# A change to a kernel

A Trainium2 kernel in raw Bass. Each change is traced through the code before it is run; then its result is given, and at the end why.

## The inputs

From the reference program:

~~~python
D_MODEL = 1024
BATCH = 1
SEQ = 512
DEPTH = 2
N_MIXERS = 2
D_FF = 4 * D_MODEL
RMS_EPS = 1e-6
NEG_INF = -1e30
GDN_HEADS = D_MODEL // 128
GDN_DK = 128
GDN_DV = 128
GDN_CONV = 5
GDN_CHUNK = 64
GDN_QKV = GDN_HEADS * (2 * GDN_DK + GDN_DV)
GDN_IN = GDN_QKV + GDN_HEADS * GDN_DV + 4 * GDN_HEADS
DSWA_CONFIGS = ((128, 1), (512, 4), (2048, 16))
DSWA_HEADS_PER_GROUP = 6
DSWA_HEAD_DIM = 64
DSWA_HEADS = len(DSWA_CONFIGS) * DSWA_HEADS_PER_GROUP
DSWA_WIDTH = DSWA_HEADS * DSWA_HEAD_DIM
REL_BUCKETS = 32
REL_MAX_DIST = 1024
N_LAYERS_A = (DEPTH + 1) // 2
N_LAYERS_B = DEPTH // 2
CTX_LEN = 256
GRID_W = 64
N_EVEN = (DEPTH + 1) // 2
N_ODD = DEPTH // 2
EPS = 1e-6
D_FOURIER = D_MODEL // 2
N_FOURIER_GROUPS = 4
FOURIER_GROUP_DIM = D_FOURIER // N_FOURIER_GROUPS
D_HYENA = D_MODEL // 2
HYENA_EMB_DIM = 33
HYENA_BANDS = (HYENA_EMB_DIM - 1) // 2
HYENA_FILTER_WIDTH = 64
HYENA_TARGET = 1e-2
HYENA_FAST_DECAY_PCT = 0.3
HYENA_SLOW_DECAY_PCT = 1.5
MLA_HEADS = 16
def setup_inputs(seed=0):
    out = dict(first_inputs(seed))
    for name, value in second_inputs(seed + 1).items():
        if name != "x":
            out[name + "_2"] = value
    return out
def setup_inputs(seed=0):
    import zlib
    import numpy as np
    out = dict(_drawn_inputs(seed))
    spreads = {}
    factors = {'norm_mix': 2.884,
     'norm_final': 2.813,
     'rel_bias': 7.22,
     'gdn_norm_w': 4.082,
     'ctx_2': 14.773,
     'norm1_2': 8.0,
     'norm2_2': 55.784,
     'b_mod_2': 3.84,
     'ffn_conv_b_2': 200.0,
     'hy_conv_b_2': 30.902,
     'hy_filt_b1_2': 8.0,
     'hy_filt_b2_2': 6.175,
     'hy_filt_b3_2': 5.754,
     'hy_freq_2': 8.0,
     'mla_q_a_norm_2': 200.0,
     'mla_kv_a_norm_2': 200.0,
     'mla_q_norm_2': 200.0,
     'mla_k_norm_2': 200.0,
     'norm_mlp': 5.451}
    for name, (base, spread) in spreads.items():
        noise = np.random.default_rng([zlib.crc32(name.encode()), seed]).standard_normal(out[name].shape)
        drawn = base * np.exp(spread * noise) if base else spread * noise
        out[name] = __import__('jax').numpy.asarray(drawn.astype(out[name].dtype))
    for name, factor in factors.items():
        out[name] = (out[name] * factor).astype(out[name].dtype)
    return out
~~~

## The kernel

This version passes the check below. Parts that the changes do not touch are left out, as marked.

~~~python
from contextlib import ExitStack, contextmanager
import math
import numpy as np
import concourse.bass as bass
from concourse import mybir
F32 = mybir.dt.float32
F32R = mybir.dt.float32r
ALU = mybir.AluOpType
ACT = mybir.ActivationFunctionType
AX = mybir.AxisListType.X
P = 128
T = 512
TC = 256
D = 1024
KD = D // P
FF1 = 4096
EPS = 1e-6
NEG = -1e30
H1, DK, CONV = 8, 128, 5
CH = 128
NCH = T // CH
QKV_TILES = 3 * H1
SMALL, LEVELS = 32, 5
DSWA = ((128, 1), (512, 4), (2048, 16))
HG, E2 = 6, 64
GT = HG * E2 // P
DW_TILES = 3 * GT
BUCKETS, MAX_DIST = 32, 1024
FT = 512
FD = 2816
FDT = FD // P
HEADS, NOPE, ROPE, VD = 16, 64, 32, 64
QK = NOPE + ROPE
QR, KR = 256, 128
KT_ALL = T + TC
RING = 4
SLOT = 8 * P
SPLIT = 2
class Order:
    def __init__(self, eng, sem, turn=None, per_turn=0):
        self.eng, self.sem, self.turn, self.per_turn, self.n = eng, sem, turn, per_turn, 0
    def add(self, ins):
        self.n += 1
        return ins.then_inc(self.sem, 1)
    def wait(self):
        self.eng.wait_ge(self.sem, self.n if self.turn is None else self.turn * self.per_turn + self.n)
    def __call__(self, ins):
        self.add(ins)
        self.wait()
    def end(self):
        assert self.turn is None or self.n == self.per_turn, f"{self.n} in a turn, not {self.per_turn}"
def rounds(eng, lo, hi, step, body):
    full = (hi - lo) // step
    if full > 1:
        with eng.Fori(0, full) as i:
            for j in range(step):
                body(i * step + (lo + j), lo + j, i)
    else:
        full = 0
    for n in range(lo + full * step, hi):
        body(n, n, 0)
def tiled(eng, total, per, body):
    rounds(eng, 0, total, per, lambda n, at, turn: body(n, turn, at % per))
class Gemm:
    def __init__(self, ap, by, kt, width=P, nt=KD, whole=None):
        self.ap, self.by, self.kt, self.width, self.nt = ap, by, kt, width, nt
        self.count, self.floats = ap.shape[0], ap.shape[2]
        self.whole = self.count if whole is None else whole
        self.seven = None
        self.rows = ap.rearrange("c p w -> (c p) w")
        self.passes = KD // nt
        self.kc = KD // nt
        self.split = by != "plain"
        self.c0 = self.s0 = 0
        self.tiles = self.count
        self.per = RING
        self.next, self.ahead = None, 0
class Core:
    STAGE_SEMS = 170
    def __init__(self, nc, ctx, gemms):
        self.nc, self.ctx = nc, ctx
        self.gemms = gemms
        c = s = 0
        for g in gemms:
            g.c0, g.s0 = c, s
            c += g.count
            s += g.whole if g.split else 0
        for g, after in zip(gemms, gemms[1:]):
            if g.split and after.split:
# ... lines 90 to 96 stand in the diff
        self.ps = [ctx.enter_context(nc.psum_tensor(f"bank{i}", [P, 512], F32)) for i in range(8)]
        self.chunk_loaded = [ctx.enter_context(nc.semaphore(f"chunk_loaded{i}")) for i in range(RING)]
        self.chunk_done, self.high_ready, self.low_ready = [ctx.enter_context(nc.semaphore(n)) for n in
                                                            ("chunk_done", "high_ready", "low_ready")]
    def sb(self, name, shape, ctx=None, dtype=F32):
        return (ctx or self.ctx).enter_context(self.nc.sbuf_tensor(name, shape, dtype))
    def halves(self, name, tokens, ctx):
        return [self.sb(f"{name}_{part}", [P, KD, tokens], ctx, F32R) for part in ("high", "low")]
    @contextmanager
    def stage(self, name, *signals, joined=False):
        nc = self.nc
# ... lines 108 to 116 stand in the diff
    def stream_weights(self, sp, upto):
        end = min(self.chunks, upto + RING)
        while self.sent < end:
            c = self.sent
            g = self.gemm_of(c)
            n0 = c - g.c0
            stop = g.whole + RING if n0 < g.whole + RING < g.count else g.count
            run = min(end, g.c0 + stop) - c
            turns = run // RING if RING <= n0 < g.whole + RING else 0
            if turns >= 2:
                with sp.Fori(0, turns) as i:
                    for j in range(RING):
                        self._load(sp, g, i * RING + (n0 + j), n0 + j, i)
                self.sent += turns * RING
            else:
                self._load(sp, g, n0, n0, 0)
                self.sent += 1
    def gemm_of(self, c):
        return next(g for g in self.gemms if g.c0 <= c < g.c0 + g.count)
    def _load(self, sp, g, n, at, turn):
        c = g.c0 + at
        if c >= RING:
            before = self.gemm_of(c - RING)
            if c - RING - before.c0 >= before.whole:
                assert isinstance(turn, int)
                before.seven.wait_raw(sp, (c - RING - before.c0 - before.whole) // 2)
            elif before.split:
                sp.wait_ge(self.low_ready, turn * RING + (before.s0 + c - RING - before.c0 + 1))
            else:
                sp.wait_ge(self.chunk_done, turn * RING + (c - RING + 1))
        sp.dma_start(self.ring[:, c % RING, 0:g.floats], g.rows[bass.ts(n, P), :]) \
          .then_inc(self.chunk_loaded[c % RING], 16)
    def raw_chunk(self, eng, g, at, turn, per_turn=RING):
        c = g.c0 + at
        eng.wait_ge(self.chunk_loaded[c % RING], (turn * (per_turn // RING) + (c // RING + 1)) * 16)
        return self.ring[:, c % RING, 0:g.floats]
    def split_high(self, act, g, n, at, turn):
        if at >= SPLIT:
            act.wait_ge(self.chunk_done, n + (g.c0 - SPLIT + 1))
        raw = self.raw_chunk(act, g, at, turn)
        act.activation(self.high[:, (g.s0 + at) % SPLIT, 0:g.floats], raw, ACT.Copy).then_inc(self.high_ready, 1)
    def split_low(self, pool, g, lo=None, hi=None):
        def chunk(n, at, turn):
            slot = (g.s0 + at) % SPLIT
            pool.wait_ge(self.high_ready, n + (g.s0 + 1))
            pool.tensor_tensor(self.low[:, slot, 0:g.floats], self.ring[:, (g.c0 + at) % RING, 0:g.floats],
                               self.high[:, slot, 0:g.floats], ALU.subtract).then_inc(self.low_ready, 1)
        rounds(pool, g.ahead if lo is None else lo, g.whole if hi is None else hi, RING, chunk)
        if hi is None and g.seven is None:
            self.split_low_next(pool, g)
    def split_low_next(self, pool, g):
        if g.next:
            after = g.next
            slot = after.s0 % SPLIT
            pool.wait_ge(self.high_ready, after.s0 + 1)
            pool.tensor_tensor(self.low[:, slot, 0:after.floats], self.ring[:, after.c0 % RING, 0:after.floats],
                               self.high[:, slot, 0:after.floats], ALU.subtract).then_inc(self.low_ready, 1)
    def split_high_next(self, act, g):
        if g.next:
            act.wait_ge(self.chunk_done, g.c0 + g.count - SPLIT + 1)
            self.split_high(act, g.next, 0, 0, 0)
    def split_high_first(self, act, g, norm, begun=False):
        first = [lambda n=n: self.split_high(act, g, n, n, 0) for n in range(SPLIT + 1)]
        if g.ahead == 0 and not begun:
            first[0]()
        if norm.late:
            norm.high(act, first[1])
            norm.square(act)
            first[2]()
            if norm.single:
                self.split_high(act, g, SPLIT + 1, SPLIT + 1, 0)
            norm.root(act)
            return SPLIT + 1 + norm.single
        first[1]()
        norm.scalar(act)
        return SPLIT
    def split_high_all(self, act, g, norm, among=None, behind=None):
        done = self.split_high_first(act, g, norm)
        lo = done
        for step, cut in enumerate(among.cuts if among else ()):
            rounds(act, lo, cut + done, RING, lambda n, at, turn: self.split_high(act, g, n, at, turn))
            among.scalar(act, step)
            lo = cut + done
        rounds(act, lo, g.count, RING, lambda n, at, turn: self.split_high(act, g, n, at, turn))
        if behind:
            behind()
        self.split_high_next(act, g)
    def parts(self, pe, g, n, at, k=None):
        pe.wait_ge(self.low_ready, n + (g.s0 + 1))
        return [t[:, (g.s0 + at) % SPLIT, 0:g.floats].rearrange("p (k m) -> p k m", k=k or g.kt) for t in (self.high, self.low)]
    def plain_chunk(self, pe, g, at, turn, per_turn=RING):
        return self.raw_chunk(pe, g, at, turn, per_turn).rearrange("p (k m) -> p k m", k=g.kt)
    @staticmethod
    def product(pe, bank, w, act, start, stop):
        (wh, wl), (ah, al) = w, act
        pe.matmul(bank, wl, ah, start=start, stop=False)
        pe.matmul(bank, wh, al, start=False, stop=False)
        return pe.matmul(bank, wh, ah, start=False, stop=stop)
    def multiply_tiles(self, pe, g, streams, drained, norm, beside=None, among=None):
        def tile(n, at, turn):
            wh, wl = self.parts(pe, g, n, at)
            for s, ((high, low), banks) in enumerate(streams):
                fewer = len(streams[0][1]) - len(banks)
                if s and not fewer:
                    pass
                elif norm.behind and s == 0 and isinstance(n, int) and n == 0:
                    pe.wait_ge(norm.behind.drained, norm.behind.first_freed)
                elif isinstance(drained, tuple):
                    pe.wait_ge(drained[at % 2], turn * (g.per // 2) + (at // 2 + 1 + fewer // 2))
                else:
                    pe.wait_ge(drained, n + (1 + fewer))
                bank = banks[at % len(banks)][:, 0:high.shape[-1]]
                if isinstance(n, int) and n == 0:
                    for k in range(g.kt):
                        pe.wait_ge(norm.rounded, norm.rounded_of(s, k))
                        pe.matmul(bank, wl[:, k, :], high[:, k, :], start=k == 0, stop=False)
                        pe.matmul(bank, wh[:, k, :], high[:, k, :], start=False, stop=False)
                    for k in range(g.kt):
                        pe.wait_ge(norm.parts_ready, s * KD + k + 1)
                        last = pe.matmul(bank, wh[:, k, :], low[:, k, :], start=False, stop=k == g.kt - 1)
                    continue
                for k in range(g.kt):
                    if isinstance(n, int) and n == SPLIT and norm.late and norm.single and k == g.kt // 2:
                        norm.tensor(pe)
                    last = self.product(pe, bank, (wh[:, k, :], wl[:, k, :]), (high[:, k, :], low[:, k, :]), k == 0, k == g.kt - 1)
            last.then_inc(self.chunk_done, 1)
        if not norm.late:
            norm.tensor(pe)
        for n in range(min(RING, g.whole)):
            tile(n, n, 0)
            if n == 1 and norm.late and not norm.single:
                norm.tensor(pe)
        if beside:
            beside.tensor(pe)
        lo = RING
        for step, cut in enumerate(among.cuts if among else ()):
            rounds(pe, lo, cut, RING, tile)
            among.tensor(pe, step)
            lo = cut
        rounds(pe, lo, g.whole, RING, tile)
    def tile_sums(self, eng, g, n):
        eng.wait_ge(self.chunk_done, n + (g.c0 + 1))
PARAMS = dict(mix=16, mlp=16, final=8, conv=QKV_TILES * CONV, gdn_norm=1, dt=16, a_log=16,
# ... lines 260 to 266 left out
class Norm:
    SIGNALS = ("norm_squared", "norm_added", "norm_summed", "norm_rooted", "norm_scaled", "norm_rounded", "norm_parts", "norm_order")
    HALF = KD // 2
    late = False
    behind = None
    def __init__(self, core, streams, squares=None):
        self.core, self.streams, self.to = core, streams, squares
    def signals(self, sems):
        self.squared, self.added, self.summed, self.rooted, self.scaled, self.rounded, self.parts_ready, self.order = sems
    def square_of(self, out):
        return out if self.to is None else self.to
    def add_squares(self, order, dve, sq):
        half = self.HALF
# ... lines 280 to 292 left out
    def squares(self, act):
        HALF = self.HALF
        for x, out, n, gain, shift, parts in self.streams:
            act.activation(self.square_of(out)[:, 0:HALF, :], x[:, 0:HALF, :], ACT.Square).then_inc(self.squared, 1)
    def roots(self, act):
        for s, (x, out, n, gain, shift, parts) in enumerate(self.streams):
            self.take_root(act, s, n)
    def scalar(self, act):
        self.squares(act)
        self.roots(act)
        done = 0
        for x, out, n, gain, shift, parts in self.streams:
            for k in range(KD):
                done += 1
                if parts is None:
                    continue
                act.wait_ge(self.scaled, done)
                if shift is None:
                    act.activation(parts[0][:, k, :], out[:, k, :], ACT.Copy).then_inc(self.rounded, 1)
                else:
                    act.activation(parts[0][:, k, :], out[:, k, :], ACT.Identity, bias=shift[:, k:k + 1])
                    act.activation(out[:, k, :], out[:, k, :], ACT.Identity, bias=shift[:, k:k + 1]).then_inc(self.rounded, 1)
    def tensor(self, pe):
        for s, (x, out, n, gain, shift, parts) in enumerate(self.streams):
            self.add_partitions(pe, s, self.square_of(out), n)
    def vector(self, dve):
        order = Order(dve, self.order)
        self.sums(dve, order)
        self.scale(dve, order)
    def sums(self, dve, order):
        HALF = self.HALF
        for s, (x, out, n, gain, shift, parts) in enumerate(self.streams):
            sq = self.square_of(out)
            order(dve.tensor_tensor(sq[:, HALF:KD, :], x[:, HALF:KD, :], x[:, HALF:KD, :], ALU.mult))
            dve.wait_ge(self.squared, s + 1)
            self.add_squares(order, dve, sq)
    def scale(self, dve, order):
        core, done = self.core, 0
        def low(out, parts, k):
            dve.wait_ge(self.rounded, done)
            dve.tensor_tensor(parts[1][:, k, :], out[:, k, :], parts[0][:, k, :], ALU.subtract).then_inc(self.parts_ready, 1)
        before = None
        for s, (x, out, n, gain, shift, parts) in enumerate(self.streams):
            dve.wait_ge(self.rooted, s + 1)
            order(dve.reciprocal(core.rstd[:, s, 0:n], core.rstd[:, s, 0:n]))
            for k in range(KD):
                dve.scalar_tensor_tensor(out=out[:, k, :], in0=x[:, k, :], scalar=gain[:, k:k + 1],
                                         in1=core.rstd[:, s, 0:n], op0=ALU.mult, op1=ALU.mult).then_inc(self.scaled, 1)
                if before:
                    low(*before)
                done += 1
                before = (out, parts, k) if parts is not None else None
        if before:
            low(*before)
class LateNorm(Norm):
    late = True
    arrived = None
    behind = None
    def __init__(self, core, streams, shifts=()):
        self.core, self.streams, self.shifts = core, streams, shifts
        self.single = int(len(streams) == 1)
    def shift_parts(self, s):
        x, sq, n, gain, parts = self.streams[-1]
        return [t[:, :, n + s:n + s + 1].rearrange("p k a -> p (k a)") for t in parts]
    def rounded_of(self, s, k):
        return s * KD + (len(self.shifts) if s == len(self.streams) - 1 else 0) + k + 1
    def high(self, act, between):
        for s, (x, sq, n, gain, parts) in enumerate(self.streams):
            if s == len(self.streams) - 1:
                for y, shift in enumerate(self.shifts):
                    act.activation(self.shift_parts(y)[0], shift, ACT.Copy).then_inc(self.rounded, 1)
            for k in range(KD):
                if self.arrived:
                    act.wait_ge(self.arrived[k], 16)
                if self.behind and s == 0:
                    act.wait_ge(self.behind.drained, k + 1)
                act.activation(parts[0][:, k, 0:n], x[:, k, :], ACT.Copy, scale=gain[:, k:k + 1]).then_inc(self.rounded, 1)
                if s == 0 and k == self.HALF - 1:
                    between()
    def square(self, act):
        for x, sq, n, gain, parts in self.streams:
            for lo in (0, self.HALF):
                ins = act.activation(sq[:, lo:lo + self.HALF, :], x[:, lo:lo + self.HALF, :], ACT.Square)
            ins.then_inc(self.squared, 1)
    def root(self, act):
        for s, (x, sq, n, gain, parts) in enumerate(self.streams):
            self.take_root(act, s, n)
    def tensor(self, pe):
        for s, (x, sq, n, gain, parts) in enumerate(self.streams):
            self.add_partitions(pe, s, sq, n)
    def vector(self, dve):
        order = Order(dve, self.order)
        rounded = 0
        for s, (x, sq, n, gain, parts) in enumerate(self.streams):
            if s == len(self.streams) - 1:
                for y, shift in enumerate(self.shifts):
                    rounded += 1
                    dve.wait_ge(self.rounded, rounded)
                    high, low = self.shift_parts(y)
                    dve.tensor_tensor(low, shift, high, ALU.subtract)
            for k in range(KD):
                rounded += 1
                dve.wait_ge(self.rounded, rounded)
                dve.scalar_tensor_tensor(out=parts[1][:, k, 0:n], in0=x[:, k, :], scalar=gain[:, k:k + 1], in1=parts[0][:, k, 0:n],
                                         op0=ALU.mult, op1=ALU.subtract).then_inc(self.parts_ready, 1)
        for s, (x, sq, n, gain, parts) in enumerate(self.streams):
            dve.wait_ge(self.squared, s + 1)
            self.add_squares(order, dve, sq)
        for s, (x, sq, n, gain, parts) in enumerate(self.streams):
            dve.wait_ge(self.rooted, s + 1)
            order(dve.reciprocal(self.core.rstd[:, s, 0:n], self.core.rstd[:, s, 0:n]))
    def drain(self, dve, order, dsts, banks, columns):
        n = self.streams[-1][2]
        order.add(dve.tensor_scalar(columns, banks[-1][:, n:n + len(banks)], 1.0, None, ALU.mult))
        for s, (dst, bank) in enumerate(zip(dsts, banks)):
            tokens = self.streams[s][2]
            order.add(dve.tensor_tensor(dst, bank[:, 0:tokens], self.core.rstd[:, s, 0:tokens], ALU.mult))
        order.wait()
    DRAIN = 3
    def normed(self, dve):
        x, sq, n, gain, parts = self.streams[0]
        for k in range(KD):
            dve.scalar_tensor_tensor(out=sq[:, k, :], in0=x[:, k, :], scalar=gain[:, k:k + 1],
                                     in1=self.core.rstd[:, 0, :], op0=ALU.mult, op1=ALU.mult)
def load_beside(sp, loads, loaded):
    for dst, src in loads:
        sp.dma_start(dst[:, :] if len(dst.shape) == 2 else dst[:, :, :], src).then_inc(loaded, 16)
class RowsGemm:
    SIGNALS = ("act_high", "act_low", "summed", "drained")
    def __init__(self, core, name, g, streams, ctx, begun=0, spare=None, both=None):
        self.core, self.g, self.streams = core, g, streams
        self.nt, self.kc, self.per_pass = g.nt, g.kc, g.count // g.passes
        self.begun = begun
        self.first_freed = (g.passes - 1) * g.nt + 1
        self.starts = [sum(s[2] for s in streams[:i]) for i in range(len(streams))]
        wide = sum(tokens for _, _, tokens, _ in streams)
        assert len(streams) * self.nt <= 8 and self.per_pass >= 2
        own = both or [core.sb(f"{name}_{part}", [P, 1 if spare else 2, self.kc, wide], ctx, F32R) for part in ("high", "low")]
        self.high, self.low = [[own[x][:, 0, :, :], spare[x] if spare else own[x][:, 1, :, :]] for x in range(2)]
    def signals(self, sems):
        self.act_high, self.act_low, self.summed, self.drained = sems
    def round_high(self, act, n, at, k):
        for (src, x, tokens, gate), lo in zip(self.streams, self.starts):
            last = act.activation(self.high[at % 2][:, :, lo:lo + tokens], src(k * self.kc, self.kc), ACT.Copy)
        last.then_inc(self.act_high, 1)
    def begin_high(self, act, hidden_ready):
        for n in range(self.begun):
            act.wait_ge(hidden_ready, (n + 1) * self.kc)
            self.round_high(act, n, n, n)
    def scalar(self, act, ready=None):
        core, g = self.core, self.g
        for p in range(g.passes):
            lo = p * self.per_pass
            def chunk(n, at, turn):
                if at >= 2:
                    act.wait_ge(core.chunk_done, n + (g.c0 - 1))
                if at == 0 and not g.ahead:
                    core.split_high(act, g, n, at, turn)
                if at == 1 and self.begun:
                    act.wait_ge(core.chunk_done, g.c0)
# ... lines 453 to 462 left out
    def tensor(self, pe, freed=None, order=range(8)):
        core, g, NT, KC = self.core, self.g, self.nt, self.kc
        high, low, act_high, act_low = self.high, self.low, self.act_high, self.act_low
        for p in range(g.passes):
            def chunk(n, at, first=False, last=False):
                wh, wl = core.parts(pe, g, n, at, KC)
                if first and not p:
# ... lines 470 to 473 left out
                    for b, bank, outs, cols in sums:
                        if freed:
                            freed(pe, b)
                        for kk in range(KC):
                            pe.matmul(bank, wl[:, kk, outs], high[0][:, kk, cols], start=kk == 0, stop=False)
                            pe.matmul(bank, wh[:, kk, outs], high[0][:, kk, cols], start=False, stop=False)
# ... lines 480 to 483 left out
                    m.then_inc(core.chunk_done, 1)
                    return
                pe.wait_ge(act_low, n + 1)
                for t in range(NT):
                    if first and p:
                        pe.wait_ge(self.drained, (p - 1) * NT + t + 1)
                    for s, ((src, x, tokens, gate), lo) in enumerate(zip(self.streams, self.starts)):
                        for kk in range(KC):
                            m = core.product(pe, core.ps[s * NT + t][:, 0:tokens],
                                             [w[:, kk, t * P:(t + 1) * P] for w in (wh, wl)],
                                             [a[at % 2][:, kk, lo:lo + tokens] for a in (high, low)],
                                             first and kk == 0, last and kk == KC - 1)
                    if last and t < NT - 1:
                        m.then_inc(self.summed, 1)
                m.then_inc(core.chunk_done, 1)
            lo, hi = p * self.per_pass, (p + 1) * self.per_pass
            chunk(lo, lo, first=True)
            rounds(pe, lo + 1, hi - 1, 2, lambda n, at, turn: chunk(n, at))
            chunk(hi - 1, hi - 1, last=True)
    def take_low(self, dve, n, at):
        k = n - at // self.per_pass * self.per_pass
        dve.wait_ge(self.act_high, n + 1)
        for (src, x, tokens, gate), lo in zip(self.streams, self.starts):
            last = dve.tensor_tensor(self.low[at % 2][:, :, lo:lo + tokens], src(k * self.kc, self.kc),
                                     self.high[at % 2][:, :, lo:lo + tokens], ALU.subtract)
# ... lines 509 to 512 left out
    def vector(self, dve):
        core, g, NT = self.core, self.g, self.nt
        for p in range(g.passes):
# ... lines 516 to 519 left out
            for t in range(NT):
                if t < NT - 1:
                    dve.wait_ge(self.summed, p * (NT - 1) + t + 1)
                else:
                    dve.wait_ge(core.chunk_done, g.c0 + hi)
                for s, (src, x, tokens, gate) in enumerate(self.streams):
                    tile, bank = p * NT + t, core.ps[s * NT + t][:, 0:tokens]
                    if gate is None:
# ... lines 528 to 532 left out
def residual_gemm_stage(core, name, g, streams, joined=False):
    with ExitStack() as ctx:
        rows = RowsGemm(core, name, g, streams, ctx)
        with core.stage(name, *RowsGemm.SIGNALS, joined=joined) as (block, *sems):
            rows.signals(sems)
            @block.sync
            def _(sp):
                core.stream_weights(sp, g.c0 + g.count)
# ... lines 541 to 555 left out
def mlp_stage(core, name, up, down, gain, behind, among=None, joined=False):
    LAST = 2
    with ExitStack() as ctx:
        both = [core.sb(f"{name}_down_{part}", [P, 2, down.kc, T], ctx, F32R) for part in ("high", "low")]
# ... lines 560 to 562 left out
        norm = LateNorm(core, [(core.x, hid[:, 0:KD, :], T, gain, parts)])
        norm.behind = behind
# ... lines 565 to 567 left out
        with core.stage(name, "up_drained", "rectified", "hidden_ready", *Norm.SIGNALS, *RowsGemm.SIGNALS,
# ... lines 569 to 575 left out
            def _(sp):
                if among:
                    sp.wait_ge(behind.drained, 1)
                    among.load(sp)
                core.stream_weights(sp, up.c0 + up.count)
                core.stream_weights(sp, down.c0 + down.count)
# ... lines 582 to 619 left out
def gdn_in_stage(core, a, g, norm, parts, conv, gate_z, par, conditions, loads):
# ... lines 621 to 623 left out
    with ExitStack() as ctx:
# ... lines 625 to 628 left out
        with core.stage("gdn_in", "loaded", "params_loaded", "cond_loaded", "cond_cleared", "drained", "convolved", "silued", "dve_order", *ARRIVED,
# ... lines 630 to 633 left out
            def _(sp):
# ... lines 635 to 639 left out
                core.stream_weights(sp, g.c0 + g.count)
# ... lines 641 to 687 left out
            def _(act):
# ... lines 689 to 692 left out
                first = core.split_high_first(act, g, norm, begun=True)
                core.split_high(act, g, first, first, 0)
                AHEAD = first + 1
# ... lines 696 to 715 left out
def gdn_gates_stage(core, wab, tri, eye, gates, conv, pick):
    TILES = 2 * H1
    with ExitStack() as ctx:
# ... lines 719 to 831 left out
class ModulationRows:
# ... lines 833 to 838 left out
        self.core, self.g, self.silu, self.columns = core, g, silu, columns
# ... lines 840 to 849 left out
    def chunk(self, pe):
# ... lines 851 to 861 left out
        last.then_inc(self.core.chunk_done, 1)
# ... lines 863 to 871 left out
    def copy(self, act):
        y = self.kept
        act.wait_ge(self.core.chunk_done, self.g.c0 + (y + 1) * self.CHUNKS)
# ... lines 875 to 893 left out
def gdn_chunks_stage(core, conv, gates, gate_z, masks, g_mod, silu, mod_columns, scratch):
# ... lines 895 to 904 left out
    first = lambda d, h: 2 * h + d
    second = lambda d, h: 2 * h + 1 - d
    with ExitStack() as ctx:
        sb = lambda name, shape: core.sb("gdn_" + name, shape, ctx)
        X = core.h[:, 0:G4, :]
# ... lines 910 to 918 left out
        R, vn, vs, S = sb("R", [P, T]), sb("v_new", [P, T]), sb("v_rest", [P, T]), sb("S", [P, G4, DK])
# ... lines 920 to 926 left out
        HALF = SLOTS * SMALL
        Qm = mats(Q[:, 0:HALF])
# ... lines 929 to 941 left out
        with core.stage("gdn_chunks", *names) as (block, *sems):
# ... lines 943 to 949 left out
            def _(sp):
                core.stream_weights(sp, g_mod.c0 + g_mod.count)
            @block.tensor
            def _(pe):
# ... lines 954 to 994 left out
                def level_q(p, lv):
# ... lines 996 to 999 left out
                    for m in range(SLOTS):
                        for b in range(4):
                            last = pe.matmul(mats(LA[:, 0:HALF])[quad(b), m, :], Am[quad(b), lv % 2, m, :], Yc[quad(b), m, :], start=True, stop=True)
                    last.then_inc(q_sums, 1)
                def level_p(p, lv):
                    pe.wait_ge(x_ready, LV * p + lv)
                    pe.wait_ge(q_ready, NL * p + lv)
                    for m in range(SLOTS):
                        for b in range(4):
                            last = pe.matmul(mats(LB[:, 0:HALF])[quad(b), m, :], Xc[quad(b), m, :], Qm[quad(b), m, :], start=True, stop=True)
                    last.then_inc(p_sums, 1)
                def join_32(p):
                    Bfull = of_slots(Bts[p % 2])
                    pe.wait_ge(y_ready, LV * p + LV)
                    for s in range(SLOTS):
                        for h in range(2):
                            for d in range(2):
                                a, b, m = first(d, h), second(d, h), d * SLOTS + s
                                last = pe.matmul(slots(LA[:, 0:HALF])[quad(b), s, :], Bfull[quad(a), m, quad(b)], Yc[quad(a), s, :], start=True, stop=True)
                    last.then_inc(w5_sums, 1)
                def join_32_end(p):
                    W5 = slots(Q[:, 0:HALF])
                    pe.wait_ge(w5_ready, p + 1)
                    pe.wait_ge(x_ready, LV * p + LV)
                    for s in range(SLOTS):
                        for h in range(2):
                            for d in range(2):
                                a, b = first(d, h), second(d, h)
                                pe.matmul(slots(LB[:, 0:HALF])[quad(a), s, :], W5[quad(b), s, :], Xc[quad(b), s, :], start=True, stop=True)
                        for d in range(2):
                            b = second(d, d)
                            last = pe.matmul(slots(LA[:, HALF:2 * HALF])[quad(b), s, :], Xc[quad(b), s, :], W5[quad(b), s, :], start=True, stop=True)
# ... lines 1032 to 1199 left out
            def _(act):
# ... lines 1201 to 1221 left out
                def keep_q(p, lv):
                    act.wait_ge(q_sums, NL * p + lv)
                    act.activation(Q[:, 0:HALF], LA[:, 0:HALF], ACT.Copy).then_inc(q_ready, 1)
                def keep_join_32(p):
                    act.wait_ge(w5_sums, p + 1)
                    act.activation(Q[:, 0:HALF], LA[:, 0:HALF], ACT.Copy).then_inc(w5_ready, 1)
# ... lines 1228 to 1234 left out
                def keep_blocks_32(p):
                    act.wait_ge(x5_sums, p + 1)
                    for d, h in ((0, 0), (1, 1)):
                        a, b = first(d, h), second(d, h)
                        last = act.activation(Xfull[quad(a), of_d(d), quad(b)], slots(LB[:, 0:HALF])[quad(a), :, :], ACT.Copy, scale=-1.0)
# ... lines 1240 to 1386 left out
            def _(dve):
# ... lines 1388 to 1430 left out
                def level_up(p, lv):
                    dve.wait_ge(p_sums, NL * p + lv)
                    dve.tensor_tensor(flat(V), flat(V), LB[:, 0:HALF], ALU.subtract).then_inc(v_ready, 1)
# ... lines 1434 to 1441 left out
                def keep_blocks_32(p):
# ... lines 1443 to 1446 left out
                    for d, h in ((0, 1), (1, 0)):
                        a, b = first(d, h), second(d, h)
                        dve.tensor_scalar(Xfull[quad(a), of_d(d), quad(b)], slots(LB[:, 0:HALF])[quad(a), :, :], -1.0, None, ALU.mult)
                    for d in range(2):
                        b, lo = second(d, d), d * SMALL
                        last = dve.tensor_scalar(Yw[quad(b), :, lo:lo + SMALL], slots(LA[:, HALF:2 * HALF])[quad(b), :, :], -1.0, None, ALU.mult)
# ... lines 1453 to 1571 left out
        self.core, self.bias0, self.bias12 = core, bias0, bias12
# ... lines 1573 to 1602 left out
def copy_gemm_stage(core, name, g, norm, parts, dst, beside):
    with core.stage(name, "drained", "copied", *beside.SIGNALS, *Norm.SIGNALS) as (block, drained, copied, *sems):
# ... lines 1605 to 1607 left out
        def _(sp):
            sp.wait_ge(norm.behind.drained, 1)
            beside.load(sp)
            core.stream_weights(sp, g.c0 + g.count // 2)
            beside.store(sp)
            core.stream_weights(sp, g.c0 + g.count // 2 + RING)
            beside.lay(sp)
            core.stream_weights(sp, g.c0 + g.count)
# ... lines 1616 to 1638 left out
def windows_stage(core, qkv, bias0, bias12, maxes, sums):
# ... lines 1640 to 1660 left out
    with ExitStack() as ctx:
# ... lines 1662 to 1789 left out
def blend_stage(core, a, qkv, stats):
    names = ("loaded", "sel_ready", "reordered", "centred", "exped", "weighed", "turned", "alpha_high", "alpha_low", "spread", "blended", "dve_order")
    with ExitStack() as ctx:
# ... lines 1793 to 1795 left out
        high, low = [sb(f"alpha_{part}", [3 * HG, T], F32R) for part in ("high", "low")]
# ... lines 1797 to 1801 left out
        with core.stage("blend", *names) as (block, loaded, sel_ready, reordered, centred, exped, weighed, turned, alpha_high, alpha_low,
# ... lines 1803 to 1811 left out
            def _(act):
# ... lines 1813 to 1815 left out
                act.activation(by_residue(high[:, :]), TURNED[0:3 * HG, :].rearrange("h (r m) -> h r m", r=4), ACT.Copy).then_inc(alpha_high, 1)
            @block.tensor
            def _(pe):
# ... lines 1819 to 1831 left out
                for n in range(DW_TILES):
                    if n >= 4:
                        pe.wait_ge(blended, n - 3)
                    pe.matmul(core.ps[n % 4][:, :], sel[:, n, :], high[:, :], start=True, stop=False)
# ... lines 1836 to 1839 left out
            def _(dve):
# ... lines 1841 to 1852 left out
                dve.tensor_tensor(by_residue(low[:, :]), TURNED[0:3 * HG, :].rearrange("h (r m) -> h r m", r=4), by_residue(high[:, :]),
# ... lines 1854 to 1884 left out
BLOCKS = BOTH // P
# ... lines 1886 to 1905 left out
        self.core, self.a, self.sn, self.w4 = core, a, sn, w4
# ... lines 1907 to 1976 left out
def both_halves(dve, part, lower, mirrored, even, odd):
    first = dve.tensor_tensor(lower, odd, even, ALU.add)
    if part == 0:
        return first, dve.tensor_tensor(mirrored, even, odd, ALU.subtract)
    return first, dve.tensor_tensor(mirrored, odd, even, ALU.subtract)
def hyena_filter_stage(core, a, sn, w4, Hr, Hi, inv_sum, dft, norm, loads):
    with ExitStack() as ctx:
# ... lines 1984 to 1994 left out
        GROUP = lambda g: ((ps[0], ps[1]), (ps[2], ps[3]))[g % 2]
# ... lines 1996 to 2001 left out
        with core.stage("filter", "loads_done", *names, *Norm.SIGNALS) as (block, loads_done, *sems):
# ... lines 2003 to 2058 left out
            def _(dve):
# ... lines 2060 to 2087 left out
                for g in range(2 * len(BANDS)):
                    p, part = g // 2, g % 2
                    H = (Hr, Hi)[part]
                    dve.wait_ge(odd_ready, g + 1)
                    first, second = both_halves(dve, part, H[:, p, 0, :], H[:, p, 1, :], GROUP(g)[0][:, :], odd[:, g % 2, :])
                    second.then_inc(taken, 1)
# ... lines 2094 to 2123 left out
def mixer_in_stage(core, g, norm, parts, uh):
# ... lines 2125 to 2128 left out
    with ExitStack() as ctx:
        padded = core.sb("hy_padded", [P, 2, JOINT + 2], ctx)
        shift = core.sb("mixer_shift", [P, RING, 2], ctx)
        with core.stage("mixer_in", "drained", "dve_order", "loop_order", *Norm.SIGNALS) as (block, drained, dve_order, loop_order, *sems):
            norm.signals(sems)
            @block.sync
            def _(sp):
                core.stream_weights(sp, g.c0 + g.count)
# ... lines 2137 to 2178 left out
def mixer_middle_stage(core, a, uh, Hr, Hi, inv_sum, dft, inverse, fourier):
# ... lines 2180 to 2184 left out
    with ExitStack() as ctx:
# ... lines 2186 to 2193 left out
        GROUP = lambda g: ((ps[2], ps[3]), (ps[4], ps[5]), (ps[0], ps[1]), (ps[6], ps[7]), (ps[0], ps[1]), (ps[6], ps[7]))[g]
        HALF = lambda m: ps[2 + m % 2][:, 0:2 * P]
# ... lines 2196 to 2199 left out
        with core.stage("mixer_middle", *names) as (block, dft_loaded, channels_loaded, fourier_loaded, inverse_loaded, gated, turned, ptok_ready, spectra, odd_ready,
# ... lines 2201 to 2210 left out
            def _(pe):
# ... lines 2212 to 2226 left out
                def halves(gr):
                    for n in range(BLOCKS):
# ... lines 2229 to 2231 left out
                        pe.matmul(HALF(m), tokens(gr, n), chan[:, :], start=True, stop=True).then_inc(half_sums, 1)
# ... lines 2233 to 2283 left out
            def _(act):
# ... lines 2285 to 2289 left out
                def halves(gr):
                    for n in range(BLOCKS):
# ... lines 2292 to 2295 left out
                        act.activation(af[:, gr % 2, n, :], HALF(m), ACT.Copy).then_inc(halved, 1)
# ... lines 2297 to 2325 left out
            def _(dve):
# ... lines 2327 to 2330 left out
                for p in range(len(BANDS)):
                    if p:
                        dve.wait_ge(products, p)
                    for part in range(2):
                        g = 2 * p + part
                        dve.wait_ge(odd_ready, g + 1)
                        first, second = both_halves(dve, part, X[:, part, 0, :], X[:, part, 1, :], GROUP(g)[0][:, :], odd[:, g % 2, :])
                        second.then_inc(taken, 1)
# ... lines 2339 to 2367 left out
def ffn_stage(core, layer, up, down, mod, with_ctx, behind, joined=False):
    streams = [0, 1]
    first, of_mod = (T, streams) if with_ctx else (T // 2, [0, 0])
    xs = (core.x[:, :, 0:first], core.xc[:, :, :] if with_ctx else core.x[:, :, first:T])
    tokens, to = (first, TC if with_ctx else T - first), (0, first)
# ... lines 2373 to 2376 left out
    col0 = (0, CTX0 if with_ctx else first)
    with ExitStack() as ctx:
# ... lines 2379 to 2381 left out
        norm = LateNorm(core, [(xs[s], squares[s], tokens[s], mod.gain(1, of_mod[s]), parts[s]) for s in streams],
                        [mod.shift(1, of_mod[s]) for s in streams])
        norm.behind = behind
# ... lines 2385 to 2390 left out
        with core.stage(f"ffn{layer}", "gate_drained", "value_drained", "convolved", "silued", "hidden_ready", "dve_order", "loop_order",
# ... lines 2392 to 2397 left out
            def _(sp):
                core.stream_weights(sp, up.c0 + up.count)
                core.stream_weights(sp, down.c0 + down.count)
# ... lines 2401 to 2472 left out
class SevenProducts:
# ... lines 2474 to 2480 left out
    def __init__(self, core, g, ctx, wide, pairs, blocks_high, blocks_low, kept, s3, slots):
        self.core, self.g, self.pairs, self.wide = core, g, pairs, wide
        g.seven = self
        self.bh, self.bl = blocks_high, blocks_low
        own = [core.sb(f"seven_weights_{part}", [P, 2, self.UNIT], ctx, F32R) for part in ("high", "low")]
        first = (g.s0 + g.whole) % SPLIT
        halves = lambda t, slot: [t[:, slot, x * self.UNIT:(x + 1) * self.UNIT] for x in range(2)]
        self.wh, self.wl = [None] * 7, [None] * 7
        for w, shared, mine, other in ((self.wh, core.high, own[0], slots[0]), (self.wl, core.low, own[1], slots[1])):
            w[self.G1], w[self.V1], w[self.S3] = mine[:, 0, :], mine[:, 1, :], other
            w[self.G0], w[self.S1] = halves(shared, first)
            w[self.S2], w[self.S4] = halves(shared, 1 - first)
# ... lines 2493 to 2571 left out
    def tensor_last(self, pe, j):
# ... lines 2573 to 2575 left out
        if j == self.pairs - 1:
            last.then_inc(self.core.chunk_done, 2 * self.pairs)
# ... lines 2578 to 2584 left out
    def slot_free(self, act, j, w):
        if j:
            act.wait_ge(self.products, self.done(j - 1, w))
        elif w in (self.G0, self.S1):
            act.wait_ge(self.core.chunk_done, self.g.c0 + self.g.whole - 1)
        elif w in (self.S2, self.S4):
            act.wait_ge(self.core.chunk_done, self.g.c0 + self.g.whole)
# ... lines 2592 to 2668 left out
def ffn_seven_stage(core, up, down, mod, pick, behind):
    H = T // 2
# ... lines 2671 to 2679 left out
    with ExitStack() as ctx:
        hid = core.sb("ffn1_hidden", [P, FDT, T], ctx)
        parts = [core.halves(f"ffn1_in{s}", H + 2 * s, ctx) for s in streams]
        norm = LateNorm(core, [(core.x[:, :, halves[s]], hid[:, 0:KD, halves[s]], H, gain, parts[s]) for s in streams], [move, move])
        norm.behind = behind
# ... lines 2685 to 2687 left out
        own = [core.sb(f"ffn1_blocks_{part}", [P, 6, KH, H], ctx, F32R) for part in ("high", "low")]
# ... lines 2689 to 2702 left out
        with core.stage("ffn1", *names, *SevenProducts.SIGNALS, *Norm.SIGNALS, *RowsGemm.SIGNALS) as (block, *sems):
# ... lines 2704 to 2717 left out
            def _(sp):
                core.stream_weights(sp, up.c0 + up.count)
                core.stream_weights(sp, down.c0 + down.count)
            @block.gpsimd
            def _(pool):
                def mix(name):
                    first, second = dict(T1=(quarter(0, 1), quarter(0, 0)), T3=(quarter(1, 1), quarter(0, 1)), T2=(quarter(1, 1), blocks["T1"]),
# ... lines 2725 to 2727 left out
                    pool.tensor_tensor(blocks[name], first, second, ALU.subtract).then_inc(mixed_ready, 1)
# ... lines 2729 to 2962 left out
def mla_in_stage(core, g, norm, parts, at, shift):
    with core.stage("mla_in", "drained", "dve_order", *Norm.SIGNALS) as (block, drained, dve_order, *sems):
        norm.signals(sems)
        @block.sync
        def _(sp):
            core.stream_weights(sp, g.c0 + g.count)
# ... lines 2969 to 2997 left out
def mla_heads_stage(core, a, g_v, g, at, qa_low, kv_low, v, qn, qr, kn, kr):
    QUADS = HEADS // 4
    with ExitStack() as ctx:
# ... lines 3001 to 3034 left out
        with core.stage("mla_heads", *names) as (block, kv_squared, q_latent_squared, kv_weighed, token_sums, kv_sums, q_latent_sums, token_rooted, kv_rooted,
# ... lines 3036 to 3044 left out
            def _(sp):
                for dst, src in ((rope, "rope"), (consts, "head_consts")):
                    sp.dma_start(whole(dst), a[src]).then_inc(loaded, 16)
                core.stream_weights(sp, g.c0 + g.count)
            @block.tensor
            def _(pe):
# ... lines 3051 to 3063 left out
                for n in range(2 * BLOCKS):
# ... lines 3065 to 3068 left out
                    last.then_inc(value_sums if n < 2 * BLOCKS - 1 else core.chunk_done, 1)
# ... lines 3070 to 3078 left out
                for p in range(8):
# ... lines 3080 to 3084 left out
                    last.then_inc(key_sums if p < 7 else core.chunk_done, 1)
# ... lines 3086 to 3094 left out
                def project(t):
                    wh, wl = core.parts(pe, g, 1 + t, 1 + t)
                    z = sum(sum(b) for b in BESIDE[:t])
                    for x in range(4):
# ... lines 3099 to 3108 left out
                        last.then_inc(q_sums if x < 3 else core.chunk_done, 1)
# ... lines 3110 to 3274 left out
def mla_attend_stage(core, qn, qr, kn, kr, v, spare, spare_q, spare_sums):
    QB = T // P
    ROW = QK
    SLOTS = 2
    HIGHS = 3
    TILES = HEADS // 2
    HALF = BLOCKS // 2
# ... lines 3282 to 3284 left out
    with ExitStack() as ctx:
# ... lines 3286 to 3303 left out
        with core.stage("mla_attend", *names) as (block, staged0, staged1, prepared, rounded, q_rest_ready, k_rest_ready, score_sums, maxed, rows_turned, row_ready,
                                                  t_sums, exped, added, weighed, totalled, inverted, o_ready, dve_order):
            staged = (staged0, staged1)
            def blocks_weighed(n):
                if n % 2:
                    return [(n // 2, x) for x in range(HALF)]
                return [(n // 2 - 1, x) for x in range(HALF, BLOCKS)] if n else []
# ... lines 3311 to 3322 left out
            def _(pool):
# ... lines 3324 to 3330 left out
                for n in range(HEADS):
                    if n + 1 < HEADS:
                        rest(n + 1)
                    for x in range(1, BLOCKS):
# ... lines 3335 to 3339 left out
                        first = exps(n, 0) if x == 1 else total[:, n % 2, :]
                        pool.tensor_tensor(total[:, n % 2, :], first, exps(n, x), ALU.add).then_inc(added, 1)
# ... lines 3342 to 3592 left out
def program(nc, a, out):
    with ExitStack() as ctx:
        gemm = {name: Gemm(a[name], *cut) for name, *cut in GEMMS}
        core = Core(nc, ctx, list(gemm.values()))
        x = core.x = core.sb("x", [P, KD, T])
        core.rstd = core.sb("rstd", [P, 2, T])
        core.ones, core.ident, core.eps = core.sb("ones", [P, P]), core.sb("ident", [P, P]), core.sb("eps", [P, 1])
        par = core.sb("params", [P, PARAM_COLS])
        core.params = lambda name, lo=0, n=None: par[:, PARAM_AT[name] + lo:PARAM_AT[name] + (PARAMS[name] if n is None else lo + n)]
        pick = core.sb("pick", [P, 4, P])
        mod_columns = core.sb("mod_columns", [P, 2 * 2 * 6 * KD])
        stored = ctx.enter_context(nc.semaphore("stored"))
        with ExitStack() as out_of_gdn:
            gate_z = core.sb("gate_z", [P, H1, T], out_of_gdn)
            gdn = out_of_gdn.enter_context(ExitStack())
# ... lines 3608 to 3615 left out
            with ExitStack() as inner:
# ... lines 3617 to 3620 left out
            with ExitStack() as inner:
# ... lines 3622 to 3624 left out
            gdn.close()
            behind = residual_gemm_stage(core, "gdn_out", gemm["gdn_out"], [(tiles_of(gate_z), x, T, None)], joined=True)
        behind = mlp_stage(core, "mlp0", gemm["mlp0_up"], gemm["mlp0_down"], core.params("mlp", 0, 8), behind, joined=True)
        with ExitStack() as win:
# ... lines 3629 to 3631 left out
            with ExitStack() as inner:
                parts = core.halves("window_in", T, inner)
                norm = LateNorm(core, [(x, qkv[:, 0:KD, :], T, core.params("mix", 8, 8), parts)])
                norm.behind = behind
# ... lines 3636 to 3638 left out
            behind = residual_gemm_stage(core, "window_out", gemm["dswa_out"], [(tiles_of(qkv), x, T, None)], joined=True)
# ... lines 3640 to 3642 left out
        mlp_stage(core, "mlp1", gemm["mlp1_up"], gemm["mlp1_down"], core.params("mlp", 8, 8), behind, FilterSines(core, a, sines, w4))
        mod = [Modulation(core, layer) for layer in range(2)]
        modulation_stage(core, mod_columns, mod)
        with ExitStack() as mix:
            core.h, core.hc = core.sb("mix_h", [P, KD, T], mix), core.sb("mix_h_ctx", [P, KD, TC], mix)
            with ExitStack() as conv:
                Hr, Hi = core.sb("Hr", [P, len(BANDS), 2, FT], conv), core.sb("Hi", [P, len(BANDS), 2, FT], conv)
                inv_sum = core.sb("hyena_inv_sum", [P, 2 * 2 * FT // P], conv)
                with ExitStack() as filt:
# ... lines 3652 to 3654 left out
                with ExitStack() as inner:
# ... lines 3656 to 3662 left out
            behind = residual_gemm_stage(core, "mixer_out", gemm["fh_out"], [(tiles_of(core.h), x, T, mod[0].gate(0, 0)),
                                                                             (tiles_of(core.hc, 0, TC), xc, TC, mod[0].gate(0, 1))], joined=True)
        behind = ffn_stage(core, 0, gemm["ffn0_up"], gemm["ffn0_down"], mod[0], True, behind, joined=True)
        with ExitStack() as mla:
            at = core.sb("mla_latents", [P, 4, BOTH], mla)
            with ExitStack() as inner:
# ... lines 3669 to 3672 left out
                norm.behind = behind
# ... lines 3674 to 3677 left out
            with ExitStack() as inner:
# ... lines 3679 to 3681 left out
            behind = residual_gemm_stage(core, "mla_out", gemm["mla_out"], [(tiles_of(qn), x, T, mod[1].gate(0, 0))], joined=True)
        ffn_seven_stage(core, gemm["ffn1_up"], gemm["ffn1_down"], mod[1], pick, behind)
# ... lines 3684 to 3731 left out
~~~

## The check

Each version is built for the chip and then run in the instruction-level simulator with its race detector on. The run must end, and the outputs must be finite and agree with the reference within bounds. A version can fail by a data race, a semaphore race, a deadlock, NaN or inf, wrong values, a read of memory that it has not written, or a refusal by the build. The simulator fills memory that was never written with NaN and refuses most reads of bytes that still belong to an earlier tile. The race detector takes semaphore waits and drains, with what follows from them, as order. Queue order serves between TensorE's matmuls and transposes, except in the row-tile case below; on another engine it does not order a compute instruction's write after an earlier compute instruction's read, whatever the distance. It also counts as data races, when nothing orders them, two engines on one PSUM bank and 32-partition quadrant, reads included; two matmuls from different row tiles of one tiling mode into one bank and quadrant; and two Pool instructions in which different Q7 cores both read or both write the same 16 partitions, the cores being counted from each operand's start partition. A wait on an engine's compute instruction covers its earlier compute instructions. Most reads of SBUF or PSUM bytes last written under another tensor's name are refused, padding included.

## Change 1, to the kernel above

~~~diff
--- before.py
+++ after.py
@@ -90,7 +90,7 @@
                 g.next, after.ahead = after, 1
         self.chunks = c
         self.sent = 0
-        self.open_sems, self.next_sem = ExitStack(), self.STAGE_SEMS
+        self.open_sems, self.open_block, self.next_sem, self.block = ExitStack(), ExitStack(), self.STAGE_SEMS, None
         sb = self.sb
         self.ring = sb("weight_ring", [P, RING, SLOT])
         self.high, self.low = sb("weights_high", [P, SPLIT, SLOT], dtype=F32R), sb("weights_low", [P, SPLIT, SLOT], dtype=F32R)
@@ -108,9 +108,12 @@
         sems = [self.open_sems.enter_context(nc.semaphore(f"{name}_{s}", num=self.next_sem + k))
                 for k, s in enumerate(signals)]
         self.next_sem += len(sems)
-        with nc.Block(name) as block:
-            yield (block, *sems)
+        if self.block is None:
+            self.block = self.open_block.enter_context(nc.Block(name))
+        yield (self.block, *sems)
         if not joined:
+            self.open_block.close()
+            self.block = None
             nc.all_engine_barrier(sems_to_clear=range(self.STAGE_SEMS, max(self.STAGE_SEMS + 1, self.next_sem)))
             self.open_sems.close()
             self.next_sem = self.STAGE_SEMS
~~~

### Trace

1. Hunks in order.
- Hunk 1, `Core.__init__`: adds an `open_block` ExitStack and `self.block = None`. No buffer, bank or semaphore number changes.
- Hunk 2, `stage`: previously every stage opened and left its own `nc.Block(name)`. Now a Block is entered only when `self.block is None`. It is left under `if not joined`, before `all_engine_barrier` and the clearing of semaphores from 170 up. No tensor, shape or index changes.

2. Which stages now share a Block? The printed `joined=True` calls are gdn_out, mlp0, window_out, mixer_out, ffn0 and mla_out. This gives the groups gdn_out+mlp0+window input, window_out+mlp1, mixer_out+ffn0+mla_in, and mla_out+ffn1. In the first group, gdn_out finds None and enters. mlp0 finds a Block and reuses it. `copy_gemm_stage` passes no `joined`, so it closes the Block, sets None and runs the barrier. The last group closes at `ffn_seven_stage`, which has no `joined` either. No printed group is left open.

3. Are semaphores reused early? With `next_sem = 170`, gdn_out takes norm-free signals 170 to 173 (`act_high, act_low, summed, drained`), provided it starts a fresh group. mlp0 starts at 174, because `next_sem += len(sems)` runs for joined stages too. The reset to 170 still follows close and barrier. `behind.drained` therefore keeps its number, and the clear meets no live wait. Numbering and clearing are exactly as before.

4. Do shared counters go wrong? `chunk_done`, `chunk_loaded`, `high_ready` and `low_ready` are absolute and never cleared by a stage. `stream_weights` starts from `self.sent`, a Python count that advances as bodies are traced. The order of bodies per engine is stage order in either form. For gdn_out followed by mlp0, sync's second body continues at the next chunk, and `_load` still waits on the chunk four back.

5. Does a boundary between joined stages lose ordering? If leaving a Block synchronised engines, these accesses would now stand alone. x is written by the residual drain and read by LateNorm.high: `act.wait_ge(self.behind.drained, k + 1)` precedes the read of `x[:, k, :]` at k=0 (1), k=4 (5) and k=7 (8). The Square reads come after all eight. VectorE's read of x[k] sits behind `rounded`, which ScalarE raised after that wait.

6. Banks: the residual stage fills 0 to 7 and VectorE drains them. The next GEMM's tile 0 waits on `norm.behind.drained` for `first_freed = (g.passes - 1) * g.nt + 1`. With one pass and nt=8 that is 1, so bank 0 is free. Later tiles use the `drained` arguments, whose call sites are left out, as is the bank of `add_partitions`.

7. SBUF reuse: after gdn_out, its `high`/`low` are freed while TensorE may still read them for t=1..7 once drained is 1. Could mlp0's first ScalarE writes land there? mlp0 allocates `both` first, [P,2,kc,512] each, then its own tensors on left-out lines. Squares go to `hid[:, 0:KD, :]` and follow drained>=8, by which time every last-chunk matmul is done. The parts' placement is not printed. In ffn1 the order is printed: `hid` first (22*2048 = 45,056 bytes), then the parts. That keeps the early-written parts above a low region, but the base of the old rows is not printed. The DMA in mlp1 is behind `sp.wait_ge(behind.drained, 1)`. These guards are written for overlap between joined stages, which would be idle if the old Block exit had held the engines.

8. Does the builder accept a second `@block.sync` on one Block? The decorator's handling of a repeated engine, including after a Fori, is not shown. The Trainium skill does not say. The same applies to two bodies' names. The semaphores of a joined group stay open until after the Block closes, so handles remain valid. SBUF contexts close while the Block is open.

9. Could instructions issued between joined stages be misplaced? Printed lines there are `core.halves`, `sb`, `LateNorm(...)` and `norm.behind = behind`, all without instructions. A few lines are left out. The barrier itself is issued after `open_block.close()`, so it lands outside the Block.

10. Weighing: numbering, clearing, group ends and x's hand-over all close. The riskiest new access is ScalarE's early write of the next stage's parts and its read of x while the previous residual GEMM finishes. `act.wait_ge(self.behind.drained, k + 1)` closes the read, and the placement of the parts is only partly visible. What remains is a race that a Block exit had hidden, or a refusal of repeated bodies; neither is shown by a printed line. The forecast is a pass.

Verdict before the run: it passes the check (chance of passing: 72 in 100).

### Result

The version failed with a data race.

~~~text
RaceCondition: Single-core race (core 0)
WRITE(weights_high) without proper synchronization with prior op READ(weights_high) which is PE instruction #3351, but this WRITE is only synchronized with PE instructions through #3348.
Prior Instruction I-5369 :  PE Matmult out=[dt.float32@bank4_set:[[512, 128], [1, 512]]] in=[dt.float32r@gdn_out_high_set+512:[[1024, 128], [1, 512]], dt.float32r@weights_high_set+1536:[[2048, 128], [1, 128]]] start_tensor_calc=False stop_tensor_calc=True tile_size=(128, 128) tile_position=(0, 0)  update:S[gdn_out_summed]++1
Current Instruction I-5569 : ACT Activation wait:S[chunk_loaded1]>=560 out=[dt.float32r@weights_high_set+1024:[[2048, 128], [1, 1024]]] in=[dt.float32@weight_ring_set+1024:[[4096, 128], [1, 1024]], 0, 1, 0] func=ActivationFunctionType.Copy  update:S[high_ready]++1
~~~

## Trying a fix

ScalarE writes 1024 elements into slot 1 of `weights_high`; TensorE #3351 still reads element 1536, slot 1 plus 512. That is `t=4` of gdn_out's last chunk, as bank4 and `gdn_out_summed` show. The writer's `chunk_loaded1>=560` is the 35th load of that ring slot, chunk 34*4+1 = 137: mlp0_up's chunk 1. `LateNorm.high` calls `first[1]` after `k=3`, behind only `drained>=4`, thus matmuls through `t=3` (#3348). `split_high` waits only for `at >= SPLIT`. Hunk 2's shared Block removed the boundary that had ordered this. Chunk 1 must wait for the preceding GEMM's last chunk, `chunk_done >= g.c0`, 136 here. Placing this in `split_high` serves every successor marked `ahead`, hence all the joined boundaries; chunk 0 already has its wait in `split_high_next`.

~~~diff
--- before.py
+++ after.py
@@ -155,5 +155,5 @@
         return self.ring[:, c % RING, 0:g.floats]
     def split_high(self, act, g, n, at, turn):
-        if at >= SPLIT:
+        if at >= SPLIT or (at and g.ahead):
             act.wait_ge(self.chunk_done, n + (g.c0 - SPLIT + 1))
         raw = self.raw_chunk(act, g, at, turn)
~~~

For `at=1` the count becomes 1+136-2+1 = 136, so every gdn_out matmul precedes the write. Pool's write of `weights_low` follows through `high_ready`. The last chunk needs nothing that ScalarE does after this point in the printed code, so a deadlock is unlikely. The main risk is a second race at a joined boundary, such as freed activation rows under the new parts, whose allocation is only partly printed. Chance of passing: 73 in 100.

The patched version passed the check.

The run confirms the missing wait; the patched version was not run on a chip. The patch cures the fault and keeps the shared Block. It gives up an overlap: ScalarE's copies for k = 4 to 6, queued behind `first[1]`, now also wait for the preceding GEMM's last chunk; the copy for k = 7 already did, through `drained`. "hence all the joined boundaries" is a guess, since `ahead` needs `g.split and after.split` and `GEMMS` is left out. The printed `split_high_first`, which passes `first[1]` to `norm.high`, is another place where the wait could stand.

## Why change 1 failed

The rule comes from the check: a write must be ordered, by waits or drains and what follows from them, after earlier reads of the same bytes on another engine. A partial drain count covers only the tiles counted, and `if at >= SPLIT` left chunk 1 with a ring wait alone. The version before the change passed, and hunk 2 changes only where a Block is entered and left, so the boundary between the two Blocks had ordered this pair. How the Block does that is not printed.

A chip would be exposed too: the Trainium skill's architecture overview says engines run in parallel unless a semaphore stands between them.

The trace in hindsight. No step visited the slots of `weights_high` and `weights_low`, the two-slot buffers that outlive a stage. Step 4 followed the counters and said "`_load` still waits on the chunk four back", which protects only `weight_ring`. It never asked what `split_high` waits for at `at` = 1.

Step 7 noticed TensorE still reading for later t, but looked only at the activation halves and left their placement open. It then took the existing guards as a sign about the old exit. The guards show no such thing, and the result suggests that the exit did order the engines.

Step 10 rested the pass on the guarded read of x, which says nothing about the weight slot. Its "neither is shown by a printed line" is false for the race: `if at >= SPLIT`, `k == self.HALF - 1` and `self.behind.drained, k + 1` give it by counting. The doubt in step 8 is settled for the builder: the program was built and simulated, and the patched version passed with the shared Block in place.

To carry over. When a change removes a Block exit between stages, list every buffer that outlives the stage, and check that the first writes of each slot in the next stage are ordered, by a wait or by what follows from one, after the last reads in the previous one, and its first reads after the last writes. A guard on a partial drain count covers only the tiles counted.
